# A change to a kernel

A Trainium2 kernel in Tile for eight cores. Each change is traced through the code before it is run; then its result is given, and at the end why.

## The inputs

From the reference program:

~~~python
D_MODEL = 1024
BATCH = 1
SEQ = 1024
DEPTH = 1
RWKV_HEAD = 64
D_RWKV = D_MODEL // 2
N_RWKV_HEADS = D_RWKV // RWKV_HEAD
DECAY_LORA = 64
AAA_LORA = 64
GATE_LORA = 160
LN_X_EPS = 64e-5
D_CONV = D_MODEL // 2
CONV_WIDTH = 3
N_MEM = 256
N_XHEADS = 4
XHEAD_DIM = D_MODEL // N_XHEADS
D_FF = 4 * D_MODEL
RMS_EPS = 1e-6
SPLITS = (D_RWKV, D_RWKV, D_RWKV, DECAY_LORA, AAA_LORA, GATE_LORA,
          D_CONV, D_CONV, D_CONV,
          D_MODEL, D_MODEL)
D_IN = sum(SPLITS)
RWKV_COLS = 3 * D_RWKV + DECAY_LORA + AAA_LORA + GATE_LORA
kernel_name = "hybrid_rwkv7_shortconv_xattn_block"
_drawn_inputs = setup_float32
def setup_float32(seed: int = 0) -> dict:
    key = jax.random.key(0)
    ks = jax.random.split(key, 32)
    it = iter(range(32))
    f32 = jnp.float32
    L = DEPTH
    def nrm(shape, scale):
        return scale * jax.random.normal(ks[next(it)], shape, f32)
    def gain(shape):
        return 1.0 + 0.05 * jax.random.normal(ks[next(it)], shape, f32)
    return {
        "x": nrm((BATCH, SEQ, D_MODEL), 1.0),
        "mem": nrm((BATCH, N_MEM, D_MODEL), 1.0),
        "norm_mix": gain((L, D_MODEL)),
        "w_in": nrm((L, D_MODEL, D_IN), D_MODEL ** -0.5),
        "b_gate": nrm((L, 2 * D_MODEL), 0.01),
        "mu_shift": jax.random.uniform(ks[next(it)], (L, RWKV_COLS), f32),
        "w0": jax.random.uniform(ks[next(it)], (L, D_RWKV), f32, -6.0, -1.0),
        "w_lora_w": nrm((L, DECAY_LORA, D_RWKV), 0.1 * DECAY_LORA ** -0.5),
        "a0": nrm((L, D_RWKV), 0.1),
        "w_lora_a": nrm((L, AAA_LORA, D_RWKV), AAA_LORA ** -0.5),
        "w_lora_g": nrm((L, GATE_LORA, D_RWKV), GATE_LORA ** -0.5),
        "k_k": 0.85 + nrm((L, D_RWKV), 0.05),
        "k_a": gain((L, D_RWKV)),
        "r_k": nrm((L, N_RWKV_HEADS, RWKV_HEAD), 0.1),
        "ln_x_w": gain((L, D_RWKV)),
        "ln_x_b": nrm((L, D_RWKV), 0.01),
        "conv_w": nrm((L, CONV_WIDTH, 1, D_CONV), CONV_WIDTH ** -0.5),
        "w_proj_a": nrm((L, D_RWKV, D_MODEL), D_RWKV ** -0.5),
        "w_proj_b": nrm((L, D_CONV, D_MODEL), D_CONV ** -0.5),
        "w_out_mix": nrm((L, D_MODEL, D_MODEL), D_MODEL ** -0.5),
        "norm_xattn": gain((L, D_MODEL)),
        "norm_mem": gain((L, D_MODEL)),
        "w_q": nrm((L, D_MODEL, D_MODEL), D_MODEL ** -0.5),
        "w_kv": nrm((L, D_MODEL, 2 * D_MODEL), D_MODEL ** -0.5),
        "w_xo": nrm((L, D_MODEL, D_MODEL), D_MODEL ** -0.5),
        "norm_mlp": gain((L, D_MODEL)),
        "w_up": nrm((L, D_MODEL, D_FF), D_MODEL ** -0.5),
        "w_down": nrm((L, D_FF, D_MODEL), D_FF ** -0.5),
        "norm_final": gain((D_MODEL,)),
    }
def setup_float32(seed=0):
    import zlib
    import numpy as np
    out = dict(_drawn_inputs(seed))
    spreads = {}
    factors = {'b_gate': 8.0,
     'w_lora_w': 8.0,
     'a0': 6.042,
     'k_k': 4.264,
     'k_a': 4.005,
     'ln_x_w': 4.198,
     'ln_x_b': 8.0,
     'norm_xattn': 8.0,
     'norm_mem': 7.587,
     'norm_mlp': 6.105}
    for name, (base, spread) in spreads.items():
        noise = np.random.default_rng([zlib.crc32(name.encode()), seed]).standard_normal(out[name].shape)
        drawn = base * np.exp(spread * noise) if base else spread * noise
        out[name] = __import__('jax').numpy.asarray(drawn.astype(out[name].dtype))
    for name, factor in factors.items():
        out[name] = (out[name] * factor).astype(out[name].dtype)
    return out
def setup_inputs():
    return {k: jnp.asarray(v).astype(jnp.bfloat16) for k, v in setup_float32(0).items()}
~~~

## The kernel

This version passes the check below. Parts that the changes do not touch are left out, as marked.

~~~python
import math
import numpy as np
import ml_dtypes
import concourse.bass as bass
from concourse import mybir
from concourse.kernels.custom_comms.mesh import tile_mesh_allgather_device
BF = mybir.dt.bfloat16
F32 = mybir.dt.float32
F32R = mybir.dt.float32r
H = mybir.dt.float16
AF = mybir.ActivationFunctionType
OP = mybir.AluOpType
AX = mybir.AxisListType
GROUPS = [list(range(8))]
P = 128
DBG = None
DBG_ON = False
A2 = 18
NRING = 9
NOUT = 4
def input_shard_spec():
    return {}
# ... lines 23 to 38 left out
def kernel(tc, ins, outs):
    nc = tc.nc
    V, S, G, T, SP = nc.vector, nc.scalar, nc.gpsimd, nc.tensor, nc.sync
# ... lines 42 to 47 left out
    def dbg(name, ap):
        if DBG_ON:
            shp = list(ap.shape)
            d = nc.dram_tensor("dbg_" + name, shp, ap.dtype)
            G.dma_start(out=d[tuple(slice(None) for _ in shp)], in_=ap)
            DBG[name] = "dbg_" + name
    with tc.sbuf_pool(name="keep", bufs=1) as kp, tc.psum_pool(name="psa", bufs=6) as ppa, tc.psum_pool(name="psb", bufs=2) as ppb:
        def ps(shape, dt=F32):
            return ppa.tile(shape, dt, name="ps", tag="ps")
        def pf(shape, dt=F32):
            return ppb.tile(shape, dt, name="pf", tag="pf")
        DTS = {BF: 2, H: 2, F32: 4, F32R: 4}
        def sb(name, shape, dt=H, **kw):
            return kp.tile(shape, dt, name=name, **kw)
        def a1(name, dt=H, n=P):
            return kp.tile([P, 4, n], dt, name=name, tag="a1", bufs=24)
        def a2(name, shape=None, dt=F32):
            return kp.tile(shape or [P, 4, P], dt, name=name, tag="a2", bufs=A2)
        def ai(name):
            return kp.tile([P, 4, P], H, name=name, tag="ai", bufs=10)
        def f4(name, shape, dt):
            return kp.tile(shape, dt, name=name, tag="f4", bufs=3)
        def after(inst, prev):
            tc.add_manual_dep(inst.ins, prev.ins.name, mybir.DependencyInfo(mybir.DependencyClass.NoSync, mybir.DependencyReason.DATA), reason="issue order")
# ... lines 72 to 78 left out
        S.dma_start(out=cst[:, 0:128], in_=ctab[:, 0:128])
# ... lines 80 to 82 left out
        ident = cst[:, 0:128]
        blk1 = cst[:, 128:256]
        cent = cst[:, 256:384]
        blkm = cst[:, 384:512]
# ... lines 87 to 89 left out
        mlevT = [cst[:, 896 + 128 * i:1024 + 128 * i] for i in range(4)]
# ... lines 91 to 111 left out
        lg = sb("lg", [P, 2, 512], BF)
        win = ins["w_in"][0].rearrange("(k p) n -> p k n", p=P)
        hist = []
        def wdma(dst, src):
            d = SP.dma_start(out=dst, in_=src)
            if len(hist) >= NOUT:
                tc.add_manual_dep(d.ins, hist[-NOUT].ins.name, mybir.DependencyInfo(mybir.DependencyClass.Sync, mybir.DependencyReason.DATA), reason="dma queue depth")
            hist.append(d)
        def wload(src, shape):
            t = kp.tile(shape, BF, name="wb", tag="wb", bufs=NRING)
            hlf = shape[1] // 2
            wdma(t[:, 0:hlf, :], src[:, 0:hlf, :])
            wdma(t[:, hlf:, :], src[:, hlf:, :])
            return t
        w_lo = sb("wlo", [P, 8, 288], BF)
        wdma(w_lo[:], win[:, :, 1536:1824])
        SP.dma_start(out=lw[0:64, :], in_=ins["w_lora_w"][0])
        SP.dma_start(out=lw[64:128, :], in_=ins["w_lora_a"][0])
        w_k = wload(win[:, :, 512:1024], [P, 8, 512])
        SP.dma_start(out=cst[:, 128:], in_=ctab[:, 128:])
        w_r = wload(win[:, :, 0:512], [P, 8, 512])
        w_v = wload(win[:, :, 1024:1536], [P, 8, 512])
        w_cc = wload(win[:, :, 1824 + 512:1824 + 1024], [P, 8, 512])
        w_cx = wload(win[:, :, 1824 + 1024:1824 + 1536], [P, 8, 512])
        w_cb = wload(win[:, :, 1824:1824 + 512], [P, 8, 512])
        mem2 = wload(ins["mem"][0].rearrange("(i p) n -> p i n", p=P), [P, 2, 1024])
        memt = [mem2[:, 0, :], mem2[:, 1, :]]
        wkv = ins["w_kv"][0].rearrange("(k p) n -> p k n", p=P)
        w_kv = kp.tile([P, 8, 256], BF, name="wb", tag="wb", bufs=NRING)
        wdma(w_kv[:, :, 0:128], wkv[:, :, bass.ds(pid_sp * 128, 128)])
        wdma(w_kv[:, :, 128:256], wkv[:, :, bass.ds(pid_sp * 128 + 1024, 128)])
        w_kvk = w_kv[:, :, 0:128]
        w_kvv = w_kv[:, :, 128:256]
        w_gt = [wload(win[:, :, 3360 + 512 * i:3360 + 512 * (i + 1)], [P, 8, 512]) for i in (2, 3, 0, 1)]
        w_gt = [w_gt[2], w_gt[3], w_gt[0], w_gt[1]]
        w_pb = wload(ins["w_proj_b"][0].rearrange("(k p) n -> p k n", p=P), [P, 4, 1024])
        w_pa = wload(ins["w_proj_a"][0].rearrange("(k p) n -> p k n", p=P), [P, 4, 1024])
        def wload2(nm):
            v = ins[nm][0].rearrange("(k p) n -> p k n", p=P)
            return [wload(v[:, :, 512 * i:512 * (i + 1)], [P, 8, 512]) for i in range(2)]
        w_o = wload2("w_out_mix")
        w_o_d = hist[-4]
        w_q = wload2("w_q")
        w_x = wload2("w_xo")
        wup = ins["w_up"][0].rearrange("(k p) n -> p k n", p=P)
        w_u = [wload(wup[:, :, 512 * i:512 * (i + 1)], [P, 8, 512]) for i in range(8)]
        wdn = ins["w_down"][0].rearrange("(k p) n -> p k n", p=P)
        w_d = [[wload(wdn[:, 8 * i:8 * (i + 1), 512 * h:512 * h + 512], [P, 8, 512]) for i in range(4)] for h in range(2)]
        identb = sb("identb", [P, P], BF)
        V.tensor_copy(identb[:], ident)
        identr = sb("identr", [P, P], F32R)
        V.tensor_copy(identr[:], ident)
        pps = ps([P, 39], BF)
        T.transpose(pps[:], prA[:], identb[0:39, 0:39])
# ... lines 166 to 168 left out
        V.tensor_scalar(out=hprm[:], in0=prm[:, 23:39], scalar1=0.5, scalar2=None, op0=OP.mult)
        omu = sb("omu", [P, 15], F32)
        V.tensor_scalar(out=omu[:], in0=prm[:, 8:23], scalar1=-1.0, scalar2=1.0, op0=OP.mult, op1=OP.add)
        ohka = sb("ohka", [P, 4], F32)
        V.tensor_scalar(out=ohka[:], in0=prm[:, 35:39], scalar1=-0.5, scalar2=1.0, op0=OP.mult, op1=OP.add)
        gmix, mu, gkk = prm[:, 0:8], prm[:, 8:23], prm[:, 31:35]
        hw0, ha0, hka = hprm[:, 0:4], hprm[:, 4:8], hprm[:, 12:16]
        rst = sb("rst", [P, 4, P])
        V.memset(rst[:], 1.0)
        V.memset(rst[:, :, 0:1], 0.0)
        def bc(ap, n):
            return ap.unsqueeze(2).to_broadcast([P, ap.shape[1], n])
        mh = sb("mh", [P, 8], F32)
        V.memset(mh[:], -0.5)
        def rms_rows(x, name, rows=P, order=None):
            ja = kp.tile([P, 512], BF, name="ja", tag="ja", bufs=1)
            jb = kp.tile([P, 512], BF, name="jb", tag="jb", bufs=1)
            sa = sb(name + "_sa", [rows, 1], F32)
            if order:
                jm = kp.tile([P, 1024], BF, name="jm", tag="hn", bufs=2)
                after(S.activation(jm[:], x, AF.Square, scale=1.0 / 32, accum_out=sa[:]), order)
                ms = sb(name + "_ms", [rows, 1], F32)
                G.tensor_scalar(out=ms[:], in0=sa[:], scalar1=1e-6, scalar2=None, op0=OP.add)
                rs = sb(name + "_rs", [rows, 1], F32)
                G.tensor_tensor(out=rs[:], in0=ms[:], in1=mh[0:rows, 0:1], op=OP.pow)
                return rs
            sbb = sb(name + "_sb", [rows, 1], F32)
            S.activation(ja[0:rows, :], x[:, 0:512], AF.Square, scale=1.0 / 32, accum_out=sa[:])
            V.scalar_tensor_tensor(out=jb[0:rows, :], in0=x[:, 512:1024], scalar=1.0 / 1024, in1=x[:, 512:1024], op0=OP.mult, op1=OP.mult, accum_out=sbb[:])
            ms = sb(name + "_ms", [rows, 1], F32)
            V.tensor_scalar(out=ms[:], in0=sa[:], scalar1=sbb[:], scalar2=1e-6, op0=OP.add, op1=OP.add)
            rs = sb(name + "_rs", [rows, 1], F32)
            G.tensor_tensor(out=rs[:], in0=ms[:], in1=mh[0:rows, 0:1], op=OP.pow)
            return rs
        def norm_T(x, name, gcol, dst, doff=0, pool=None, order=None, rs=None):
            norm_T2(norm_T1(x, name, order, rs), gcol, dst, doff, pool or ps)
        def norm_T1(x, name, order=None, rs=None):
            rs = rs or rms_rows(x, name, order=order)
            hn = kp.tile([P, 1024], H, name=name + "_hn", tag="hn", bufs=2)
            S.activation(hn[:, 0:384], x[:, 0:384], AF.Copy, scale=rs[:])
            V.tensor_scalar(out=hn[:, 384:1024], in0=x[:, 384:1024], scalar1=rs[:], scalar2=None, op0=OP.mult)
            return hn
        def norm_T2(hn, gcol, dst, doff, pool):
            pa = pool([P, 4, P], H)
            pb = pool([P, 4, P], H)
            for k in (4, 5, 6, 7, 3, 0, 1, 2):
                T.transpose((pa if k < 4 else pb)[:, k % 4, :], hn[:, k * 128:(k + 1) * 128], ident)
            V.tensor_tensor(out=dst[:, 4:8, doff:doff + P], in0=pb[:], in1=bc(gcol[:, 4:8], P), op=OP.mult)
            for k in range(2):
                S.activation(dst[:, k, doff:doff + P], pa[:, k, :], AF.Copy, scale=gcol[:, k:k + 1])
            V.tensor_tensor(out=dst[:, 2:4, doff:doff + P], in0=pa[:, 2:4, :], in1=bc(gcol[:, 2:4], P), op=OP.mult)
        hT = sb("hT", [P, 8, 130])
        rs_x = rms_rows(xr[:], "x")
        jh = kp.tile([2, 1024], BF, name="jh", tag="hn", bufs=2)
        msh = sb("msh", [2, 1], F32)
        S.activation(jh[:], xh[:], AF.Square, scale=1.0 / 32, accum_out=msh[:])
        V.tensor_scalar(out=msh[:], in0=msh[:], scalar1=1e-6, scalar2=None, op0=OP.add)
        rsh = sb("rsh", [2, 1], F32)
        G.tensor_tensor(out=rsh[:], in0=msh[:], in1=mh[0:2, 0:1], op=OP.pow)
        g_i = G.tensor_tensor(out=rsh[:], in0=rsh[:], in1=flag[:], op=OP.mult)
        hnh = kp.tile([2, 1024], H, name="hnh", tag="hn", bufs=2)
        norm_T(xr[:], "x", gmix, hT, doff=2, rs=rs_x)
        V.tensor_scalar(out=hnh[:], in0=xh[:], scalar1=rsh[:], scalar2=None, op0=OP.mult)
        after(G.memset(lg[0:96, 1, :], 0.0), g_i)
        after(G.dma_start(out=lg[:, 0, :], in_=ins["w_lora_g"][0, 0:128, :]), g_i)
        after(G.dma_start(out=lg[96:128, 1, :], in_=ins["w_lora_g"][0, 128:160, :]), g_i)
        prow_load(G, prB, [("norm_mem", 8), ("conv_w", 12), ("b_gate", 16), ("r_k", 4), ("ln_x_w", 4), ("ln_x_b", 4), ("norm_xattn", 8), ("norm_mlp", 8)], order=g_i)
        phh = ps([P, 8, 2], H)
        for k in range(8):
            T.transpose(phh[:, k, :], hnh[:, k * 128:(k + 1) * 128], ident[0:2, 0:2])
        V.tensor_tensor(out=hT[:, :, 0:2], in0=phh[:], in1=bc(gmix, 2), op=OP.mult)
        def proj_tile(w, c0, mucol, dst):
            p = ps([P, 130])
            for k in range(8):
                T.matmul(p[:], w[:, k, c0:c0 + 128], hT[:, k, :], start=(k == 0), stop=(k == 7))
            q = sb("mq", [P, P], F32, tag="mq", bufs=3)
            S.activation(q[:], p[:, 1:129], AF.Copy, scale=mu[:, mucol:mucol + 1])
            V.scalar_tensor_tensor(out=dst, in0=p[:, 2:130], scalar=omu[:, mucol:mucol + 1], in1=q[:], op0=OP.mult, op1=OP.add)
        with tc.manual_schedule(engines={mybir.EngineType.PE}):
            def plain_tile(w, c0, n, p, off):
                for k in range(8):
                    T.matmul(p, w[:, k, c0:c0 + 128], hT[:, k, off:off + n], start=(k == 0), stop=(k == 7))
            raws = {"r": kp.tile([P, 4, 130], H, name="rraw"), "v": kp.tile([P, 4, 130], H, name="vraw")}
# ... lines 252 to 254 left out
            sg = sb("sg", [P, 2, P])
            hold = {}
            def u_raw(nm, w, hp):
                p = pf([P, 130])
                plain_tile(w, hp * 128, 130, p[:], 0)
                S.copy(raws[nm][:, hp, :], p[:])
            def u_cc(ct):
                p = pf([P, 130])
                plain_tile(w_cc, ct * 128, 130, p[:], 0)
                hold["ccs"] = sb("ccs", [P, 130], tag="mq2", bufs=2)
                S.copy(hold["ccs"][:], p[:])
            def u_cx(ct):
                p = pf([P, 130])
                plain_tile(w_cx, ct * 128, 130, p[:], 0)
                V.tensor_tensor(out=uT[:, ct, :], in0=p[:], in1=hold["ccs"][:], op=OP.mult)
            def u_cb(ct):
                if ct == 0:
                    hold["cb"] = pf([P, 4, P])
                plain_tile(w_cb, ct * 128, 128, hold["cb"][:, ct, :], 2)
                if ct == 3:
                    S.copy(cbs[:], hold["cb"][:])
            def u_gt(q, i):
                if i == 0:
                    hold["g"] = pf([P, 4, P])
                plain_tile(w_gt[q], i * 128, 128, hold["g"][:, i, :], 2)
                if i == 3:
                    for j in range(4):
                        S.activation(thg[:, q * 4 + j, :], hold["g"][:, j, :], AF.Tanh, scale=0.5, bias=hbg[:, q * 4 + j:q * 4 + j + 1])
            def u_gd(j):
                gd = sb("gd%d" % j, [P, P], tag="gd", bufs=2)
                proj_tile(w_lo, 128 + 32 * j, 13 + j, gd[:])
                tg = sb("tg%d" % j, [P, P], tag="gd", bufs=2)
                S.activation(tg[:], gd[:], AF.Tanh, scale=0.5)
                G.tensor_scalar(out=sg[:, j, :], in0=tg[:], scalar1=0.5, scalar2=0.5, op0=OP.mult, op1=OP.add)
            def lerp(nm, mucol, eng):
                raw = raws[nm]
                o = a1(nm + "T")
                d = a1(nm + "d")
                eng.tensor_tensor(out=d[:], in0=raw[:, :, 1:129], in1=raw[:, :, 2:130], op=OP.subtract)
                eng.tensor_tensor(out=d[:], in0=d[:], in1=bc(mu[:, mucol:mucol + 4], P), op=OP.mult)
                eng.tensor_tensor(out=o[:], in0=d[:], in1=raw[:, :, 2:130], op=OP.add)
                return o
            units = []
            for nm, w in (("r", w_r), ("v", w_v)):
                units += [(u_raw, nm, w, hp) for hp in range(4)]
            for ct in range(4):
                units += [(u_cc, ct), (u_cx, ct)]
            units += [(u_cb, ct) for ct in range(4)]
            for q in (2, 3, 0, 1):
                units += [(u_gt, q, i) for i in range(4)]
            def fill(n=1):
                for _ in range(n):
                    if units:
                        f, *args = units.pop(0)
                        f(*args)
            wdad = sb("wdad", [P, P])
# ... lines 311 to 314 left out
            for hp in range(4):
                T.matmul(pw[:, hp, :], lw[0:64, hp * 128:(hp + 1) * 128], wdad[0:64, :], start=True, stop=True)
            for hp in range(4):
                T.matmul(pa_[:, hp, :], lw[64:128, hp * 128:(hp + 1) * 128], wdad[64:128, :], start=True, stop=True)
            thw = a2("thw")
            tha = a1("tha")
            for hp in range(4):
                S.activation(thw[:, hp, :], pw[:, hp, :], AF.Tanh, scale=0.5, bias=hw0[:, hp:hp + 1])
            kT = a1("kT")
            for hp in range(4):
                proj_tile(w_k, hp * 128, 4 + hp, kT[:, hp, :])
            for hp in range(4):
                S.activation(tha[:, hp, :], pa_[:, hp, :], AF.Tanh, scale=0.5, bias=ha0[:, hp:hp + 1])
            ksq = a1("ksq", BF)
            for hp in range(4):
                S.activation(ksq[:, hp, :], kT[:, hp, :], AF.Square, scale=gkk[:, hp:hp + 1])
            def head_rsqrt(sq, red, op, cval, name, rdt=F32R, idm=None, pre=0, post=0):
                fill(pre)
                pn = ps([P, 8])
                for hp in range(4):
                    T.matmul(pn[:, 2 * hp:2 * hp + 2], sq[:, hp, :], red.rearrange("p (a b) -> p a b", b=64)[:, :, 0], start=True, stop=True)
                n8 = sb(name + "_n8", [P, 8], F32)
                V.tensor_scalar(out=n8[:], in0=pn[:], scalar1=cval, scalar2=None, op0=op)
                r8 = sb(name + "_r8", [P, 8], rdt)
                ri = G.tensor_tensor(out=r8[:], in0=n8[:], in1=mh[:], op=OP.pow)
                fill(post)
                pe = ps([P, 4, P])
                for hh in range(8):
                    par, hp = hh // 4, hh % 4
                    T.matmul(pe[par * 64:par * 64 + 64, hp, :], r8[:, 2 * hp + par:2 * hp + par + 1].to_broadcast([P, 64]), identr[:] if idm is None else idm, start=True, stop=True)
                return pe, ri
            pkn, kn_i = head_rsqrt(ksq, blk1, OP.max, 1e-24, "kn", pre=3, post=2)
            c05 = 0.5 * math.exp(-0.5)
            lgw = a2("lgw")
            V.tensor_scalar(out=lgw[:], in0=thw[:], scalar1=-c05, scalar2=-c05, op0=OP.mult, op1=OP.add)
            gs = a2("gs")
            V.tensor_tensor_scan(out=gs[:].rearrange("p a b -> p (a b)"), data0=rst[:].rearrange("p a b -> p (a b)"), data1=lgw[:].rearrange("p a b -> p (a b)"), initial=0.0, op0=OP.mult, op1=OP.add)
            gm = sb("gm", [P, 4], F32)
            V.tensor_copy(gm[:], gs[:, :, 63])
            gx = a2("gx", [P, 4, 129])
            V.tensor_tensor(out=gx[:, :, 1:129], in0=gs[:], in1=bc(gm[:], P), op=OP.subtract)
            V.tensor_scalar(out=gx[:, :, 0], in0=gm[:], scalar1=-1.0, scalar2=None, op0=OP.mult)
            e1 = a2("e1", [P, 4, 129])
            S.activation(e1[:], gx[:], AF.Exp)
            ei = a2("ei")
            ei_i = S.activation(ei[:], gx[:, :, 1:129], AF.Exp, scale=-1.0)
            kx = a1("kx")
            V.tensor_tensor(out=kx[:], in0=kT[:], in1=bc(gkk, P), op=OP.mult)
            kxe = a2("kxe")
            V.tensor_tensor(out=kxe[:], in0=kx[:], in1=e1[:, :, 0:128], op=OP.mult)
            asg = a1("asg")
            V.tensor_scalar(out=asg[:], in0=tha[:], scalar1=0.5, scalar2=0.5, op0=OP.mult, op1=OP.add)
            kxa = a1("kxa")
            V.tensor_tensor(out=kxa[:], in0=kx[:], in1=asg[:], op=OP.mult)
            kxi = a2("kxi")
            V.tensor_tensor(out=kxi[:], in0=kxa[:], in1=ei[:], op=OP.mult)
            ab = a2("ab", dt=F32R)
            V.scalar_tensor_tensor(out=ab[:], in0=pkn[:], scalar=-1.0, in1=kxe[:], op0=OP.mult, op1=OP.mult)
            bb = a2("bb", dt=F32R)
            bb_i = V.tensor_tensor(out=bb[:], in0=pkn[:], in1=kxi[:], op=OP.mult)
            kf = a1("kf")
            for hp in range(4):
                S.activation(kf[:, hp, :], tha[:, hp, :], AF.Identity, scale=hka[:, hp:hp + 1], bias=ohka[:, hp:hp + 1])
            ef = a1("ef")
            for hp in range(4):
                S.activation(ef[:, hp, :], gx[:, hp, 1:129], AF.Exp, scale=-1.0, bias=gx[:, hp, 128:129])
            k2 = a1("k2")
            G.tensor_tensor(out=k2[:], in0=kT[:], in1=kf[:], op=OP.mult)
            rn = a2("rn")
            S.copy(rn[:], pkn[:])
            last = {"pe": None, "v": None, "s": None}
            def chain(kind, first, lst=None):
                if last[kind] is not None:
                    after(first, last[kind])
                last[kind] = lst or first
            def amat_half(o, lh, rh, mask, par, chained):
                p = ps([P, 4, P])
                r0 = par * 64
                mm = [T.matmul(p[:, hp, :], lh[r0:r0 + 64, hp, :], rh[r0:r0 + 64, hp, :], start=True, stop=True) for hp in range(4)]
                v = V.tensor_tensor(out=o[:, par * 4:par * 4 + 4, :], in0=p[:], in1=mask.unsqueeze(1).to_broadcast([P, 4, P]), op=OP.mult)
                if chained:
                    chain("v", v)
            def amat(lh, rh, mask, name, chained=False):
                o = a2(name, [P, 8, P], H)
                for par in range(2):
                    amat_half(o, lh, rh, mask, par, chained)
                return o
            LT = a2("LT", [P, 8, P], H)
            Xs = [[None, None], [None, None]]
            mT = [a2("mT%d" % lv, [P, 8, P], H) for lv in range(4)]
            def lmask(eng, dst, g, msk):
                return eng.tensor_tensor(out=dst, in0=LT[:, g * 4:g * 4 + 4, :], in1=msk.unsqueeze(1).to_broadcast([P, 4, P]), op=OP.mult)
            idb = ident.unsqueeze(1).to_broadcast([P, 4, P])
            fill()
            pls = []
            for g in range(2):
                p = ps([P, 4, P])
                r0 = g * 64
                for hp in range(4):
                    T.matmul(p[:, hp, :], bb[r0:r0 + 64, hp, :], ab[r0:r0 + 64, hp, :], start=True, stop=True)
                pls.append(p)
            fill()
            x0ts = []
            for g in range(2):
                chain("v", V.tensor_tensor(out=LT[:, g * 4:g * 4 + 4, :], in0=pls[g][:], in1=mstr.unsqueeze(1).to_broadcast([P, 4, P]), op=OP.mult))
                x0t = ai("x0t")
                chain("v", lmask(V, x0t[:], g, mlev[0]))
                chain("v", V.tensor_tensor(out=x0t[:], in0=x0t[:], in1=idb, op=OP.add))
                chain("v", lmask(V, mT[0][:, g * 4:g * 4 + 4, :], g, mlevT[0]))
                x0ts.append(x0t)
            def x0_stage(g):
                p = ps([P, 4, P], H)
                for i in range(4):
                    T.transpose(p[:, i, :], x0ts[g][:, i, :], ident)
                x0 = ai("x0")
                S.copy(x0[:], p[:])
                Xs[g] = [x0, x0ts[g]]
            x0_stage(0)
            fill()
            vT = lerp("v", 8, G)
            for lv in (1, 2, 3):
                for g in range(2):
                    lmask(V if lv == 1 else G, mT[lv][:, g * 4:g * 4 + 4, :], g, mlevT[lv])
            ppsB = ps([P, 64], BF)
            T.transpose(ppsB[:], prB[:], identb[0:64, 0:64])
            prmB = sb("prmB", [P, 64], F32)
            after(V.tensor_copy(prmB[:], ppsB[:]), last["v"])
            hbg = sb("hbg", [P, 16], F32)
            G.tensor_scalar(out=hbg[:], in0=prmB[:, 20:36], scalar1=0.5, scalar2=None, op0=OP.mult)
            gmem, cw, rk, lnw, lnb, gxa, gmlp = prmB[:, 0:8], prmB[:, 8:20], prmB[:, 36:40], prmB[:, 40:44], prmB[:, 44:48], prmB[:, 48:56], prmB[:, 56:64]
            kb = a2("kb", dt=F32R)
            G.tensor_tensor(out=kb[:], in0=k2[:], in1=ei[:], op=OP.mult)
            kk = a1("kk")
            G.tensor_tensor(out=kk[:], in0=kx[:], in1=rn[:], op=OP.mult)
            e0 = sb("e0", [P, 4, 129])
            after(G.memset(e0[:, :, 0:1], 1.0), kn_i)
            S.activation(e0[:, :, 1:129], gs[:], AF.Exp)
            epc = sb("epc", [P, 4], F32)
            S.activation(epc[:], gs[:, :, 127], AF.Exp)
            a0t = a1("a0t")
            G.tensor_tensor(out=a0t[:], in0=kk[:], in1=e0[:, :, 0:128], op=OP.mult)
            bp = a1("bp")
            G.tensor_tensor(out=bp[:], in0=kk[:], in1=asg[:], op=OP.mult)
            G.tensor_tensor(out=bp[:], in0=bp[:], in1=ef[:], op=OP.mult)
            kp_ = a1("kp_")
            G.tensor_tensor(out=kp_[:], in0=k2[:], in1=ef[:], op=OP.mult)
            dg = a1("dg", n=64)
            i64 = sb("i64", [P, 64])
            G.tensor_tensor(out=i64[:], in0=ident[:, 0:64], in1=ident[:, 64:128], op=OP.add)
            G.tensor_tensor(out=dg[:], in0=i64[:].unsqueeze(1).to_broadcast([P, 4, 64]), in1=bc(epc[:], 64), op=OP.mult)
            akT = a2("akT", [P, 8, P], H)
            rhs = a2("rhs", [P, 8, P], H)
            vt = a1("vt")
            bpt = a1("bpt")
            kpt = a1("kpt")
            def hcol(tl, hh):
                par, hp = hh // 4, hh % 4
                return tl[:, hp, par * 64:par * 64 + 64]
            def tmaj(src, o, m2=None, dt=H):
                p = ps([P, 4, P], dt)
                if m2 is None:
                    mm = [T.transpose(p[:, hp, :], src[:, hp, :], ident) for hp in range(4)]
                else:
                    mm = [T.matmul(p[:, hp, :], src[:, hp, :], m2, start=True, stop=True) for hp in range(4)]
                if o is rhs:
                    for par in range(2):
                        S.copy(rhs[:, par * 4:par * 4 + 4, 0:64], p[:, :, par * 64:par * 64 + 64])
                else:
                    S.copy(o[:], p[:])
            def akv():
                pav = ps([P, 8, 64])
                for hh in range(8):
                    T.matmul(pav[:, hh, :], akT[:, hh, :], hcol(vt, hh), start=True, stop=True)
                V.tensor_copy(rhs[:, :, 64:128], pav[:])
            X8 = a2("X8", [P, 8, P], H)
            XT8 = a2("XT8", [P, 8, P], H)
            for lv in range(4):
# ... lines 492 to 503 left out
                elif lv == 3:
                    tmaj(vT, vt, cent, F32)
                    tmaj(a0t, rhs)
                else:
                    fill()
                new = []
                for g in range(2):
                    x, xt = Xs[g]
                    t1 = ts[g]
                    p1 = ps([P, 4, P])
                    mm = [T.matmul(p1[:, i, :], xt[:, i, :], t1[:, i, :], start=True, stop=True) for i in range(4)]
                    p2 = ps([P, 4, P])
                    mm += [T.matmul(p2[:, i, :], t1[:, i, :], xt[:, i, :], start=True, stop=True) for i in range(4)]
                    xn = ai("xn")[:] if lv < 3 else X8[:, g * 4:g * 4 + 4, :]
                    chain("s", S.copy(xn, p1[:]))
                    xtn = ai("xtn")[:] if lv < 3 else XT8[:, g * 4:g * 4 + 4, :]
                    if g == 0:
                        chain("v", V.tensor_copy(xtn, p2[:]))
                    else:
                        chain("s", S.copy(xtn, p2[:]))
                    new.append([xn, xtn])
                Xs = new
            akv()
            t32 = a1("t32", n=64)
            cps = (V.tensor_copy, S.copy)
            t32v = t32[:].rearrange("p a b -> p (a b)").rearrange("p (h n) -> p h n", h=8)
            for j in range(2):
                lo, hi = slice(j * 64, j * 64 + 32), slice(j * 64 + 32, j * 64 + 64)
                p = ps([P, 8, 32])
                for hh in range(8):
                    T.matmul(p[hi, hh, :], LT[lo, hh, hi], X8[lo, hh, lo], start=True, stop=True)
                cps[j](t32v[hi, :, :], p[hi, :, :])
            fill()
            for j in range(2):
                lo, hi = slice(j * 64, j * 64 + 32), slice(j * 64 + 32, j * 64 + 64)
                if j == 0:
                    p = ps([P, 8, 32])
                    for hh in range(8):
                        T.matmul(p[hi, hh, :], XT8[hi, hh, hi], t32v[hi, hh, :], start=True, stop=True)
                    S.copy(X8[hi, :, lo], p[hi, :, :])
                p = ps([P, 8, 32])
                for hh in range(8):
                    T.matmul(p[lo, hh, :], t32v[hi, hh, :], XT8[hi, hh, hi], start=True, stop=True)
                V.tensor_copy(XT8[lo, :, hi], p[lo, :, :])
            tmaj(bp, bpt)
# ... lines 549 to 566 left out
            for g in range(2):
# ... lines 568 to 570 left out
                chain("vs"[g], (V.tensor_copy, S.copy)[g](wu[:, g * 4:g * 4 + 4, :], p[:]))
            fill()
            mn = a1("mn")
            pm = ps([P, 4, 64])
            pN = ps([P, 4, 64])
            for hh in range(8):
                par, hp = hh // 4, hh % 4
                o = slice(par * 64, par * 64 + 64)
                T.matmul(pm[o, hp, :], wu[:, hh, 0:64], hcol(bpt, hh), start=True, stop=True)
            for hh in range(8):
                par, hp = hh // 4, hh % 4
                o = slice(par * 64, par * 64 + 64)
                T.matmul(pN[o, hp, :], hcol(bpt, hh), wu[:, hh, 64:128], start=True, stop=False)
                T.matmul(pN[o, hp, :], hcol(kpt, hh), hcol(vt, hh), start=False, stop=True)
            mn_v = V.tensor_tensor(out=mn[:, :, 0:64], in0=dg[:], in1=pm[:], op=OP.subtract)
            mn_i = S.copy(mn[:, :, 64:128], pN[:])
            chain("v", mn_v)
            chain("s", mn_i)
            mnall = sb("mnall", [P, 8, 512], tag="m8")
            tile_mesh_allgather_device(tc, mnall[:], mn[:].rearrange("p a b -> p (a b)"), "R p f -> S p R f", replica_groups=GROUPS)
            tc.add_manual_dep(w_o_d.ins, mn_v.ins.name, mybir.DependencyInfo(mybir.DependencyClass.Sync, mybir.DependencyReason.DATA), reason="leave the queue to the exchange")
            rT = lerp("r", 0, G)
            rb = a2("rb", dt=F32R)
            G.tensor_tensor(out=rb[:], in0=rT[:], in1=e1[:, :, 1:129], op=OP.mult)
            r0t = a1("r0t")
            G.tensor_tensor(out=r0t[:], in0=rT[:], in1=e0[:, :, 1:129], op=OP.mult)
            rkk = a1("rkk")
            G.tensor_tensor(out=rkk[:], in0=rT[:], in1=k2[:], op=OP.mult)
            G.tensor_tensor(out=rkk[:], in0=rkk[:], in1=bc(rk, P), op=OP.mult)
            u_gd(0)
            arbT = amat(bb, rb, minc, "arbT")
            u_gd(1)
            arkT = amat(kb, rb, minc, "arkT")
            fill()
            pg = ps([P, 4, P])
            for hp in range(4):
                for j in range(2):
                    T.matmul(pg[:, hp, :], lg[:, j, hp * 128:(hp + 1) * 128], sg[:, j, :], start=(j == 0), stop=(j == 1))
            gT = a1("gT")
            S.copy(gT[:], pg[:])
            pq = ps([P, 4, P])
            for hh in range(8):
                par, hp = hh // 4, hh % 4
                T.matmul(pq[par * 64:par * 64 + 64, hp, :], wu[:, hh, 0:64], arbT[:, hh, :], start=True, stop=True)
            qT = a1("qT")
            V.tensor_tensor(out=qT[:], in0=r0t[:], in1=pq[:], op=OP.subtract)
            fill()
            py = ps([P, 4, P])
            for hh in range(8):
                par, hp = hh // 4, hh % 4
                o = slice(par * 64, par * 64 + 64)
                T.matmul(py[o, hp, :], wu[:, hh, 64:128], arbT[:, hh, :], start=True, stop=False)
                T.matmul(py[o, hp, :], hcol(vt, hh), arkT[:, hh, :], start=False, stop=True)
            y0 = a1("y0")
            S.copy(y0[:], py[:])
            fill(2)
            tall = f4("tall", [P, 8, 4, 64], H)
            after(G.memset(tall[:, 0, :, :], 0.0), kn_i)
            tbd = a1("tbd")
            after(G.memset(tbd[:], 0.0), kn_i)
            mnv = mnall[:].rearrange("p c (a b) -> p c a b", a=4)
            V.tensor_copy(tall[:, 1, :, :], mnv[:, 0, :, 64:128])
            for c in range(1, 7):
                for par in range(2):
                    o = slice(par * 64, par * 64 + 64)
                    p = ps([P, 4, 64])
                    for hp in range(4):
                        if par == 1:
                            T.matmul(p[o, hp, :], ident[o, o], mnv[o, c, hp, 64:128], start=True, stop=False)
                        T.matmul(p[o, hp, :], mnv[o, c, hp, 0:64], tall[o, c, hp, :], start=(par == 0), stop=True)
                    if par == 0:
                        V.tensor_tensor(out=tall[o, c + 1, :, :], in0=p[o, :, :], in1=mnv[o, c, :, 64:128], op=OP.add)
                    else:
                        S.copy(tall[o, c + 1, :, :], p[o, :, :])
                if c == 2:
# ... lines 646 to 661 left out
            for i in range(3):
                G.tensor_tensor(out=cv[i][:], in0=uT[:, :, i:i + 128], in1=bc(cw[:, 4 * i:4 * i + 4], P), op=OP.mult)
            G.tensor_tensor(out=cv[0][:], in0=cv[0][:], in1=cv[1][:], op=OP.add)
            G.tensor_tensor(out=cv[0][:], in0=cv[0][:], in1=cv[2][:], op=OP.add)
            obT = a1("obT")
            G.tensor_tensor(out=obT[:], in0=cv[0][:], in1=cbs[:], op=OP.mult)
            dbg("obT", obT[:])
            pyy = ps([P, 4, P])
            T.matmul(pyy[:], ident, y0[:], start=True, stop=False)
            ym = [T.matmul(pyy[:, hp, :], tbd[:, hp, :], qT[:, hp, :], start=False, stop=(hp == 3)) for hp in range(4)]
            for hp in range(3):
                after(ym[hp + 1], ym[hp])
            ysq = a1("ysq", BF)
            S.activation(ysq[:], pyy[:], AF.Square)
            pvr, _ = head_rsqrt(ysq, blkm, OP.add, 64e-5, "yn", H, ident, pre=1, post=5)
            for i in range(2):
                norm_T2(hnm[i], gmem, mnT, i * 128, ps)
            yg = a2("yg")
            V.tensor_tensor(out=yg[:], in0=pyy[:], in1=g1[:], op=OP.mult)
            yh = a1("yh")
            V.tensor_tensor(out=yh[:], in0=pvr[:], in1=yg[:], op=OP.mult)
            oaT = a1("oaT")
            V.tensor_tensor(out=oaT[:], in0=yh[:], in1=g2[:], op=OP.add)
            dbg("oaT", oaT[:])
            fill(len(units))
            mb = a2("mb", [P, 8, P], H)
            for half in range(2):
                p = pf([P, 4, P])
                for i in range(4):
                    ct = half * 4 + i
                    for k in range(4):
                        T.matmul(p[:, i, :], w_pb[:, k, ct * 128:(ct + 1) * 128], obT[:, k, :], start=(k == 0), stop=(k == 3))
                V.scalar_tensor_tensor(out=mb[:, half * 4:half * 4 + 4, :], in0=thg[:, 8 + half * 4:12 + half * 4, :], scalar=1.0, in1=p[:], op0=OP.add, op1=OP.mult)
        mgT = a2("mgT", [P, 8, P], H)
        for half in range(2):
# ... lines 697 to 704 left out
        x1 = f4("x1", [P, 1024], F32)
        def rowmm(lhs, w, xin, xout, scale):
            for half in range(2):
                p = ps([P, 512])
                for k in range(8):
                    T.matmul(p[:], lhs[:, k, :], w[half][:, k, :], start=(k == 0), stop=(k == 7))
                sl = slice(half * 512, half * 512 + 512)
                V.scalar_tensor_tensor(out=xout[:, sl], in0=p[:], scalar=scale, in1=xin[:, sl], op0=OP.mult, op1=OP.add)
# ... lines 713 to 788 left out
        G.dma_start(out=gfin[:], in_=ins["norm_final"][:].partition_broadcast(P))
        x3 = f4("x3", [P, 1024], F32)
        sf = sb("sf", [P, 2], F32)
        pay0 = kp.tile([P, 512], BF, name="pay0", tag="ja", bufs=1)
        pay1 = kp.tile([P, 514], BF, name="pay1")
        outv = out[0].rearrange("(r p) f -> p r f", p=P)
        rsf = sb("rsf", [P, 1], F32)
        for half in range(2):
# ... lines 797 to 803 left out
            if half == 0:
                V.tensor_tensor(out=pay0[:], in0=x3[:, sl], in1=gfin[:, sl], op=OP.mult)
                oall0 = kp.tile([P, 8, 512], BF, name="wb", tag="wb", bufs=NRING)
                tile_mesh_allgather_device(tc, oall0[:], pay0[:], "R p f -> S p R f", replica_groups=GROUPS)
            else:
# ... lines 809 to 813 left out
                oall1 = kp.tile([P, 8, 514], BF, name="oall1", tag="kva")
# ... lines 815 to 817 left out
        V.tensor_tensor(out=rs8[:], in0=oall1[:, :, 512], in1=oall1[:, :, 513], op=OP.add)
        on = kp.tile([P, 8, 512], BF, name="wb", tag="wb", bufs=NRING)
# ... lines 820 to 828 left out
~~~

## The check

Each version is built for the chip and then run in the instruction-level simulator with its race detector on. The run must end, and the outputs must be finite and agree with the reference within bounds. A version can fail by a data race, a semaphore race, a deadlock, NaN or inf, wrong values, a read of memory that it has not written, or a refusal by the build. The simulator fills memory that was never written with NaN and refuses most reads of bytes that still belong to an earlier tile. Tile gives a tile its slot at its first write; tiles of one tag take their slots in the order in which the code first writes them, while other ready work may be reordered; a deadlock over slots is found when the kernel is built. The race detector takes semaphore waits and drains, with what follows from them, as order. Queue order serves between TensorE's matmuls and transposes, except in the row-tile case below; on another engine it does not order a compute instruction's write after an earlier compute instruction's read, whatever the distance. It also counts as data races, when nothing orders them, two engines on one PSUM bank and 32-partition quadrant, reads included; two matmuls from different row tiles of one tiling mode into one bank and quadrant; and two Pool instructions in which different Q7 cores both read or both write the same 16 partitions, the cores being counted from each operand's start partition. A wait on an engine's compute instruction covers its earlier compute instructions. Most reads of SBUF or PSUM bytes last written under another tensor's name are refused, padding included.

## Change 1, to the kernel above

~~~diff
--- before.py
+++ after.py
@@ -129,8 +129,8 @@
         SP.dma_start(out=lw[64:128, :], in_=ins["w_lora_a"][0])
         w_k = wload(win[:, :, 512:1024], [P, 8, 512])
         SP.dma_start(out=cst[:, 128:], in_=ctab[:, 128:])
+        w_v = wload(win[:, :, 1024:1536], [P, 8, 512])
         w_r = wload(win[:, :, 0:512], [P, 8, 512])
-        w_v = wload(win[:, :, 1024:1536], [P, 8, 512])
         w_cc = wload(win[:, :, 1824 + 512:1824 + 1024], [P, 8, 512])
         w_cx = wload(win[:, :, 1824 + 1024:1824 + 1536], [P, 8, 512])
         w_cb = wload(win[:, :, 1824:1824 + 512], [P, 8, 512])
@@ -146,11 +146,11 @@
         w_gt = [w_gt[2], w_gt[3], w_gt[0], w_gt[1]]
         w_pb = wload(ins["w_proj_b"][0].rearrange("(k p) n -> p k n", p=P), [P, 4, 1024])
         w_pa = wload(ins["w_proj_a"][0].rearrange("(k p) n -> p k n", p=P), [P, 4, 1024])
+        w_pa_d = hist[-2]
         def wload2(nm):
             v = ins[nm][0].rearrange("(k p) n -> p k n", p=P)
             return [wload(v[:, :, 512 * i:512 * (i + 1)], [P, 8, 512]) for i in range(2)]
         w_o = wload2("w_out_mix")
-        w_o_d = hist[-4]
         w_q = wload2("w_q")
         w_x = wload2("w_xo")
         wup = ins["w_up"][0].rearrange("(k p) n -> p k n", p=P)
@@ -217,6 +217,9 @@
             for k in range(2):
                 S.activation(dst[:, k, doff:doff + P], pa[:, k, :], AF.Copy, scale=gcol[:, k:k + 1])
             V.tensor_tensor(out=dst[:, 2:4, doff:doff + P], in0=pa[:, 2:4, :], in1=bc(gcol[:, 2:4], P), op=OP.mult)
+        pwm = ps([P, 512])
+        for _ in range(13):
+            T.matmul(pwm[:], rst[:, 0, :], rst[:].rearrange("p a b -> p (a b)"), start=True, stop=True)
         hT = sb("hT", [P, 8, 130])
         rs_x = rms_rows(xr[:], "x")
         jh = kp.tile([2, 1024], BF, name="jh", tag="hn", bufs=2)
@@ -273,11 +276,12 @@
                 plain_tile(w_cb, ct * 128, 128, hold["cb"][:, ct, :], 2)
                 if ct == 3:
                     S.copy(cbs[:], hold["cb"][:])
-            def u_gt(q, i):
-                if i == 0:
+            def u_gt(q, i, h):
+                if i == 0 and h == 0:
                     hold["g"] = pf([P, 4, P])
-                plain_tile(w_gt[q], i * 128, 128, hold["g"][:, i, :], 2)
-                if i == 3:
+                for k in range(4 * h, 4 * h + 4):
+                    T.matmul(hold["g"][:, i, :], w_gt[q][:, k, i * 128:i * 128 + 128], hT[:, k, 2:130], start=(k == 0), stop=(k == 7))
+                if i == 3 and h == 1:
                     for j in range(4):
                         S.activation(thg[:, q * 4 + j, :], hold["g"][:, j, :], AF.Tanh, scale=0.5, bias=hbg[:, q * 4 + j:q * 4 + j + 1])
             def u_gd(j):
@@ -285,7 +289,7 @@
                 proj_tile(w_lo, 128 + 32 * j, 13 + j, gd[:])
                 tg = sb("tg%d" % j, [P, P], tag="gd", bufs=2)
                 S.activation(tg[:], gd[:], AF.Tanh, scale=0.5)
-                G.tensor_scalar(out=sg[:, j, :], in0=tg[:], scalar1=0.5, scalar2=0.5, op0=OP.mult, op1=OP.add)
+                V.tensor_scalar(out=sg[:, j, :], in0=tg[:], scalar1=0.5, scalar2=0.5, op0=OP.mult, op1=OP.add)
             def lerp(nm, mucol, eng):
                 raw = raws[nm]
                 o = a1(nm + "T")
@@ -295,13 +299,13 @@
                 eng.tensor_tensor(out=o[:], in0=d[:], in1=raw[:, :, 2:130], op=OP.add)
                 return o
             units = []
-            for nm, w in (("r", w_r), ("v", w_v)):
+            for nm, w in (("v", w_v), ("r", w_r)):
                 units += [(u_raw, nm, w, hp) for hp in range(4)]
             for ct in range(4):
                 units += [(u_cc, ct), (u_cx, ct)]
             units += [(u_cb, ct) for ct in range(4)]
             for q in (2, 3, 0, 1):
-                units += [(u_gt, q, i) for i in range(4)]
+                units += [(u_gt, q, i, h) for i in range(4) for h in range(2)]
             def fill(n=1):
                 for _ in range(n):
                     if units:
@@ -343,7 +347,7 @@
                     par, hp = hh // 4, hh % 4
                     T.matmul(pe[par * 64:par * 64 + 64, hp, :], r8[:, 2 * hp + par:2 * hp + par + 1].to_broadcast([P, 64]), identr[:] if idm is None else idm, start=True, stop=True)
                 return pe, ri
-            pkn, kn_i = head_rsqrt(ksq, blk1, OP.max, 1e-24, "kn", pre=3, post=2)
+            pkn, kn_i = head_rsqrt(ksq, blk1, OP.max, 1e-24, "kn", pre=0, post=4)
             c05 = 0.5 * math.exp(-0.5)
             lgw = a2("lgw")
             V.tensor_scalar(out=lgw[:], in0=thw[:], scalar1=-c05, scalar2=-c05, op0=OP.mult, op1=OP.add)
@@ -374,7 +378,7 @@
             bb_i = V.tensor_tensor(out=bb[:], in0=pkn[:], in1=kxi[:], op=OP.mult)
             kf = a1("kf")
             for hp in range(4):
-                S.activation(kf[:, hp, :], tha[:, hp, :], AF.Identity, scale=hka[:, hp:hp + 1], bias=ohka[:, hp:hp + 1])
+                V.tensor_scalar(out=kf[:, hp, :], in0=tha[:, hp, :], scalar1=hka[:, hp:hp + 1], scalar2=ohka[:, hp:hp + 1], op0=OP.mult, op1=OP.add)
             ef = a1("ef")
             for hp in range(4):
                 S.activation(ef[:, hp, :], gx[:, hp, 1:129], AF.Exp, scale=-1.0, bias=gx[:, hp, 128:129])
@@ -431,10 +435,10 @@
                 Xs[g] = [x0, x0ts[g]]
             x0_stage(0)
             fill()
-            vT = lerp("v", 8, G)
-            for lv in (1, 2, 3):
+            vT = lerp("v", 8, V)
+            for lv in (1, 2):
                 for g in range(2):
-                    lmask(V if lv == 1 else G, mT[lv][:, g * 4:g * 4 + 4, :], g, mlevT[lv])
+                    lmask(V, mT[lv][:, g * 4:g * 4 + 4, :], g, mlevT[lv])
             ppsB = ps([P, 64], BF)
             T.transpose(ppsB[:], prB[:], identb[0:64, 0:64])
             prmB = sb("prmB", [P, 64], F32)
@@ -451,6 +455,8 @@
             S.activation(e0[:, :, 1:129], gs[:], AF.Exp)
             epc = sb("epc", [P, 4], F32)
             S.activation(epc[:], gs[:, :, 127], AF.Exp)
+            for g in range(2):
+                lmask(G, mT[3][:, g * 4:g * 4 + 4, :], g, mlevT[3])
             a0t = a1("a0t")
             G.tensor_tensor(out=a0t[:], in0=kk[:], in1=e0[:, :, 0:128], op=OP.mult)
             bp = a1("bp")
@@ -523,6 +529,15 @@
                         chain("s", S.copy(xtn, p2[:]))
                     new.append([xn, xtn])
                 Xs = new
+                if lv == 0:
+                    rT = lerp("r", 0, G)
+                    rb = a2("rb", dt=F32R)
+                    G.tensor_tensor(out=rb[:], in0=rT[:], in1=e1[:, :, 1:129], op=OP.mult)
+                    r0t = a1("r0t")
+                    G.tensor_tensor(out=r0t[:], in0=rT[:], in1=e0[:, :, 1:129], op=OP.mult)
+                    rkk = a1("rkk")
+                    G.tensor_tensor(out=rkk[:], in0=rT[:], in1=k2[:], op=OP.mult)
+                    G.tensor_tensor(out=rkk[:], in0=rkk[:], in1=bc(rk, P), op=OP.mult)
             akv()
             t32 = a1("t32", n=64)
             cps = (V.tensor_copy, S.copy)
@@ -588,20 +603,11 @@
             chain("s", mn_i)
             mnall = sb("mnall", [P, 8, 512], tag="m8")
             tile_mesh_allgather_device(tc, mnall[:], mn[:].rearrange("p a b -> p (a b)"), "R p f -> S p R f", replica_groups=GROUPS)
-            tc.add_manual_dep(w_o_d.ins, mn_v.ins.name, mybir.DependencyInfo(mybir.DependencyClass.Sync, mybir.DependencyReason.DATA), reason="leave the queue to the exchange")
-            rT = lerp("r", 0, G)
-            rb = a2("rb", dt=F32R)
-            G.tensor_tensor(out=rb[:], in0=rT[:], in1=e1[:, :, 1:129], op=OP.mult)
-            r0t = a1("r0t")
-            G.tensor_tensor(out=r0t[:], in0=rT[:], in1=e0[:, :, 1:129], op=OP.mult)
-            rkk = a1("rkk")
-            G.tensor_tensor(out=rkk[:], in0=rT[:], in1=k2[:], op=OP.mult)
-            G.tensor_tensor(out=rkk[:], in0=rkk[:], in1=bc(rk, P), op=OP.mult)
+            tc.add_manual_dep(w_pa_d.ins, mn_v.ins.name, mybir.DependencyInfo(mybir.DependencyClass.Sync, mybir.DependencyReason.DATA), reason="leave the queue to the exchange")
             u_gd(0)
+            u_gd(1)
             arbT = amat(bb, rb, minc, "arbT")
-            u_gd(1)
             arkT = amat(kb, rb, minc, "arkT")
-            fill()
             pg = ps([P, 4, P])
             for hp in range(4):
                 for j in range(2):
@@ -614,7 +620,7 @@
                 T.matmul(pq[par * 64:par * 64 + 64, hp, :], wu[:, hh, 0:64], arbT[:, hh, :], start=True, stop=True)
             qT = a1("qT")
             V.tensor_tensor(out=qT[:], in0=r0t[:], in1=pq[:], op=OP.subtract)
-            fill()
+            fill(2)
             py = ps([P, 4, P])
             for hh in range(8):
                 par, hp = hh // 4, hh % 4
@@ -623,7 +629,7 @@
                 T.matmul(py[o, hp, :], hcol(vt, hh), arkT[:, hh, :], start=False, stop=True)
             y0 = a1("y0")
             S.copy(y0[:], py[:])
-            fill(2)
+            fill(6)
             tall = f4("tall", [P, 8, 4, 64], H)
             after(G.memset(tall[:, 0, :, :], 0.0), kn_i)
             tbd = a1("tbd")
@@ -673,7 +679,7 @@
                 after(ym[hp + 1], ym[hp])
             ysq = a1("ysq", BF)
             S.activation(ysq[:], pyy[:], AF.Square)
-            pvr, _ = head_rsqrt(ysq, blkm, OP.add, 64e-5, "yn", H, ident, pre=1, post=5)
+            pvr, _ = head_rsqrt(ysq, blkm, OP.add, 64e-5, "yn", H, ident, pre=2, post=9)
             for i in range(2):
                 norm_T2(hnm[i], gmem, mnT, i * 128, ps)
             yg = a2("yg")
~~~

### Trace

1. The hunks in order:
   - The loads of `w_v` and `w_r` swap (tag wb, 9 slots).
   - `w_pa_d = hist[-2]` replaces `w_o_d = hist[-4]`.
   - Thirteen matmuls into a new PSUM tile `pwm` (tag ps, 6 bufs) read `rst`.
   - `u_gt` is split into halves of four k steps each. `sg` moves from Pool to Vector, and the units put v before r and list each `u_gt` twice.
   - `head_rsqrt` for `kn` takes pre=0, post=4.
   - `kf` moves from ScalarE to Vector.
   - `lerp("v")` and the mask of `mT[2]` move to Vector, and the mask of `mT[3]` moves later on Pool.
   - `rT`, `rb`, `r0t` and `rkk` move from after the exchange to the end of lv 0.
   - The manual dependency now holds the first DMA of `w_pa`. `u_gd(1)` moves up, and the fill counts change.

2. Ring wb. The new order is w_k, w_v, w_r, w_cc, w_cx, w_cb, mem2, w_kv, gt(2) = 9 tiles, then gt(3), gt(0), gt(1), w_pb, w_pa = 10 to 14. Tile 10 needs one release, which `w_k` gives after the four `proj_tile(w_k, ...)`. Tiles 11 and 12 need `w_v` and `w_r`, whose units are the first eight. Even with no release counted from mem2 or w_kv, w_pb needs `w_cc` and w_pa needs `w_cx`, which `u_cx(3)`, the 16th unit, gives up. None of these units reads w_pa or a later tile. The swap is consistent with the order of use.

3. The moved dependency. `hist[-2]` directly after the w_pa load is its first half, since `wload` appends two DMAs. Does `mn_v` depend on w_pa, which would close a cycle? `mn_v` reads `dg` and `pm`. On the PE it stands behind the fills, and no unit in the list touches w_pb, w_pa, w_o or anything later: the last weight named is `w_gt[q]`. w_pa is needed only after the exchange. If w_pa holds up the SP queue, it waits for `mn_v`, which the exchange's source `mn` needs as well. The second half of w_pa has no tie to the first, but it writes other bytes of the same tile. The removed edge on w_o guarded no data, only queue load, and the depth edges in `wdma` remain. No cycle is found, and no printed line still names `w_o_d`.

4. `pwm`. The operands are `rst[:, 0, :]`, [128, 128], and `rst` flattened to [128, 512], both the default float16. The output is 512 fp32, one bank, which the Trainium skill gives as the limit of one matmul. `V.memset(rst[:], 1.0)` and the zeroing of column 0 come earlier in the code. Each matmul has start=True, so each overwrites, and the PE is the sole accessor. Nothing reads `pwm`; its release follows the last matmul. Closed.

5. The split of `u_gt`. For i=0, h=0: `hold["g"]` is allocated and k=0..3 run with start at k=0. For h=1: k=4..7 run with stop at 7. The next unit is i=1, h=0, whose start clears the written-bits of the whole bank. Can that clear hit an open group? Group i has finished by then, because units are popped in order, and cleared bits leave the data of group i-1 in place. Between the halves of one group only other code runs, in ps tiles or in the other pf buffer. Every bank holds one live tile, so no foreign start falls on this bank. The middle trip i=2 repeats this; at i=3, h=1 the four Tanh reads follow all 32 matmuls. The accumulation is intact.

6. `hbg` is read in `u_gt`. The first gate unit is number 21 (4+4+8+4=20 before it). `hbg` is assigned after the third bare `fill()`, when 7 units have run. Closed.

7. Fill count against `vT`. post=4 emits v0 to v3, so all of `raws["v"]` is traced. The two bare fills and the third give r0, r1, r2. `vT = lerp("v", 8, V)` therefore reads four written slices. The earlier version had 5+3=8 units here; now it is 7.

8. Is `raws["r"]` complete when `rT = lerp("r", 0, G)` is traced at the end of lv 0? r3 must be the 8th unit. The printed tail is `elif lv == 3: ... else: fill()`; the leading branch is left out (lines 492 to 503). If lv 0 reaches `else`, r3 is emitted before the lerp. The leading branch takes another lv. `akT`, which needs `kb` and `ab`, is a candidate for it, since no printed line writes `akT` and `akv()` reads it after the loop. If the hidden branch were lv 0 with no fill, slice hp=3 of `rraw` would be unwritten. This is a point that an unseen line decides; nothing printed shows the fault.

9. Other inputs of the moved block: `e1`, `e0`, `k2` and `rk` are all assigned before the loop. `rb`, `r0t`, `rkk` are first consumed after the exchange, so every name exists in time.

10. Tag a1, 24 bufs. First writes: tha, kT, ksq, kx, asg, kxa, kf, ef, k2, d and vT of v, kk, a0t, bp, kp_, dg = 16; then d and rT of r, r0t, rkk = 20; vt, t32, bpt, t64, and probably kpt = 25; mn = 26. By mn, tha, ksq, kxa, kf and others have had their last reads, none depending on mn. gT, qT, y0, tbd also find free slots. No slot cycle.

11. Tag a2, 18 bufs: thw, lgw, gs, gx, e1, ei, kxe, kxi, ab, bb, rn, LT, mT0 = 13, mT1, mT2 = 15, kb 16, mT3 17. `rb` and `akT` come next, at 18 and 19 in some order. thw, lgw, kxe, kxi, gx and gs are dead before then, and ei and rn end at kb and kk. e1 now ends at `rb`, earlier than before. X8, XT8, rhs and the later tiles have room. The kb/mT3 exchange of order costs nothing, and mT3 is needed only at lv 3.

12. `kf` on Vector: two [P, 1] scalars, `hka` and `ohka`. The Trainium skill requires two pointer scalars of one instruction to share a dtype. `ohka` is F32; `hprm`'s tile line is left out, though `prm` sits beside F32 `omu` and `prmB` is F32. The formula is equal: tha*hka + ohka. All operands start at partition 0.

13. `lerp` on Vector: subtraction, broadcast multiply in place, and addition on SBUF tiles: legal. `lmask` for `mT[2]` was already run on Vector for lv 1. `sg` on Vector reads SBUF `tg` and writes SBUF `sg`. Tag gd (2 bufs): gd0, tg0, gd1, tg1; gd1 takes gd0's slot after Tanh, tg1 takes tg0's after the Vector read. Closed.

14. Fill counts later. Before the exchange one unit fewer has run; after it 2+6 replaces 1+1+2, so from `tall` on the total is three higher than before. `cv` and `obT` need units 16 and 20, which are still reached before them. `fill(len(units))` still empties the list, gates included, before `mb` reads `thg`. pre=2 and post=9 use pf only, while `pyy`, `pn` and `pe` hold three of six ps buffers.

15. Weighing. No cycle over slots or queues, no shared bank and no unwritten operand follows from the printed lines. The riskiest new access is the read of `raws["r"]` at lv 0, closed by the printed `else: fill()` provided lv 0 takes it; the dtype of `hprm` is a lesser doubt. The forecast is a pass.

Verdict before the run: it passes the check (chance of passing: 83 in 100).

### Result

The version passed the check.

## Why change 1 passed

A near version read memory that it had not written, or went out of bounds:

~~~text
concourse.bass_interp.WorkerFailure: Worker process crashed during simulation: 1 (exit code 1), 2 (exit code 1), 3 (exit code 1), 4 (exit code 1), 5 (exit code 1), 6 (exit code 1), 7 (exit code 1), 8 (exit code 1)
Worker 1 raised RuntimeError: Attempt to read data for sbuf tensor vraw_336 (id: 73) accessed memory that's partially uninitialized
(The other workers' errors are in this exception's `raised`, and on stderr.)
~~~

From that version to this one (the hunks that bear on the fault; 3 others are left out):

~~~diff
--- before.py
+++ after.py
@@ -300,5 +300,5 @@
                 return o
             units = []
-            for nm, w in (("r", w_r), ("v", w_v)):
+            for nm, w in (("v", w_v), ("r", w_r)):
                 units += [(u_raw, nm, w, hp) for hp in range(4)]
             for ct in range(4):
@@ -348,5 +348,5 @@
                     T.matmul(pe[par * 64:par * 64 + 64, hp, :], r8[:, 2 * hp + par:2 * hp + par + 1].to_broadcast([P, 64]), identr[:] if idm is None else idm, start=True, stop=True)
                 return pe, ri
-            pkn, kn_i = head_rsqrt(ksq, blk1, OP.max, 1e-24, "kn", pre=0, post=3)
+            pkn, kn_i = head_rsqrt(ksq, blk1, OP.max, 1e-24, "kn", pre=0, post=4)
             c05 = 0.5 * math.exp(-0.5)
             lgw = a2("lgw")
@@ -467,12 +469,4 @@
             G.tensor_tensor(out=i64[:], in0=ident[:, 0:64], in1=ident[:, 64:128], op=OP.add)
             G.tensor_tensor(out=dg[:], in0=i64[:].unsqueeze(1).to_broadcast([P, 4, 64]), in1=bc(epc[:], 64), op=OP.mult)
-            rT = lerp("r", 0, G)
-            rb = a2("rb", dt=F32R)
-            G.tensor_tensor(out=rb[:], in0=rT[:], in1=e1[:, :, 1:129], op=OP.mult)
-            r0t = a1("r0t")
-            G.tensor_tensor(out=r0t[:], in0=rT[:], in1=e0[:, :, 1:129], op=OP.mult)
-            rkk = a1("rkk")
-            G.tensor_tensor(out=rkk[:], in0=rT[:], in1=k2[:], op=OP.mult)
-            G.tensor_tensor(out=rkk[:], in0=rkk[:], in1=bc(rk, P), op=OP.mult)
             akT = a2("akT", [P, 8, P], H)
             rhs = a2("rhs", [P, 8, P], H)
@@ -536,4 +530,13 @@
                     new.append([xn, xtn])
                 Xs = new
+                if lv == 0:
+                    rT = lerp("r", 0, G)
+                    rb = a2("rb", dt=F32R)
+                    G.tensor_tensor(out=rb[:], in0=rT[:], in1=e1[:, :, 1:129], op=OP.mult)
+                    r0t = a1("r0t")
+                    G.tensor_tensor(out=r0t[:], in0=rT[:], in1=e0[:, :, 1:129], op=OP.mult)
+                    rkk = a1("rkk")
+                    G.tensor_tensor(out=rkk[:], in0=rT[:], in1=k2[:], op=OP.mult)
+                    G.tensor_tensor(out=rkk[:], in0=rkk[:], in1=bc(rk, P), op=OP.mult)
             akv()
             t32 = a1("t32", n=64)
~~~

The place most easily broken is the count of fill units traced before each `lerp`, because a `lerp` reads all four head slices of its raw tile and `fill` alone writes them. Before `vT = lerp("v", 8, V)` the passing version runs post=4 plus three bare `fill()` calls, 7 units. With `(("v", w_v), ("r", w_r))` the first four are v's, so `vraw` is whole.

The near version listed r first and ran post=3 plus the same three, 6 units: r's four and only two of v's. Its `lerp` therefore read a half-written `vraw`, which is the message's "sbuf tensor vraw_336 (id: 73) accessed memory that's partially uninitialized". Swapping the unit order is the protecting line; post=4 alone would have given 7, still one v slice short.

Putting r second creates the mirror need: r3 is the eighth unit. The near version's r `lerp` stood before the lv loop, where only seven units would now have run. The passing version moves it under `if lv == 0:`, after a `fill()` in the loop; which branch lv 0 takes is partly left out, but the pass shows r was whole.

The rule comes from the check's text and the message: most reads of SBUF never written are refused.

On a chip. No chip run of this version is shown, and a pass in the simulator leaves that open.

The trace in hindsight. The forecast was right. Step 7 decided it, with step 8 for r: 4+3=7 units, v's four first, r3 eighth. Step 14's count, "from `tall` on the total is three higher than before", can be checked. After the third bare fill the total is one lower (7 against 8); the later fills are 2+6=8 against 1+1+2=4, so the total is 15 against 12 plus equal loop fills: three higher. The count holds. Step 8 rested on lines left out, as did the `hprm` dtype in step 12 and the `akT` order in step 11; the pass settles in the simulator that r was written and that the build took `kf` on Vector.

To carry over. When a change reorders a list of filler units or alters the fill counts, recount the units traced before each consumer and check that every slice it reads is among them.
